# SwiGLU up-projection: three plain tiles and nineteen fast seven-product tiles per FFN, with the store, bank and counter schedule refitted

A Trainium2 kernel in raw Bass, reviewed for correctness before it was run.

## The reference

~~~python
import jax, jax.numpy as jnp
from jax import lax
import numpy as np
D_MODEL = 1024
BATCH = 1
SEQ = 1024
DEPTH = 1
MEM_LEN = 256
RW_HEADS = 8
RW_HEAD_DIM = 64
RW_WIDTH = RW_HEADS * RW_HEAD_DIM
DECAY_LORA = 64
AAA_LORA = 64
GATE_LORA = 128
RW_COLS = 3 * RW_WIDTH + DECAY_LORA + AAA_LORA + GATE_LORA
GN_EPS = 64e-5
ML_HEADS = 4
ML_HEAD_DIM = 128
ML_WIDTH = ML_HEADS * ML_HEAD_DIM
ML_CONV = 4
ML_CHUNK = 64
ML_COLS = 4 * ML_WIDTH + 2 * ML_HEADS
ML_NORM_EPS = 1e-6
IN_COLS = RW_COLS + ML_COLS + 2 * D_MODEL
D_FF = 2816
FFN_HALF = 0.5
XA_HEADS = 4
XA_HEAD_DIM = D_MODEL // XA_HEADS
NORM_EPS = 1e-5
kernel_name = "hybrid_rwkv7_mlstm_macaron_memxattn"
def _split(z, sizes):
    idx = np.cumsum(sizes)[:-1].tolist()
    return jnp.split(z, idx, axis=-1)
def _shift(u, j):
    if j == 0:
        return u
    return jnp.pad(u[:, :-j], ((0, 0), (j, 0), (0, 0)))
def _rmsnorm(x, g):
    xf = x.astype(jnp.float32)
    r = xf * lax.rsqrt(jnp.mean(xf * xf, axis=-1, keepdims=True) + NORM_EPS)
    return (r * g.astype(jnp.float32)).astype(x.dtype)
def _swiglu(h, w_gate, w_up, w_down):
    return (jax.nn.silu(h @ w_gate) * (h @ w_up)) @ w_down
def _causal_conv(u, w, b):
    out = b
    for j in range(ML_CONV):
        out = out + w[j] * _shift(u, j)
    return out
def _rwkv7_scan(r, decay, k, v, kk, kka):
    bsz, _, nh, n = r.shape
    def step(state, xs):
        r_t, w_t, k_t, v_t, kk_t, b_t = xs
        sa = jnp.einsum('bhvk,bhk->bhv', state, -kk_t)
        state = (state * w_t[:, :, None, :] + sa[..., None] * b_t[:, :, None, :]
                 + v_t[..., None] * k_t[:, :, None, :])
        return state, jnp.einsum('bhvk,bhk->bhv', state, r_t)
    xs = tuple(jnp.moveaxis(t, 1, 0) for t in (r, decay, k, v, kk, kka))
    init = jnp.zeros((bsz, nh, n, n), jnp.float32)
    _, y = lax.scan(step, init, xs)
    return jnp.moveaxis(y, 0, 1)
def _mlstm_chunkwise(q, k, v, i_pre, f_pre):
    bsz, seq, nh, dk = q.shape
    dv = v.shape[-1]
    nc, cl = seq // ML_CHUNK, ML_CHUNK
    def chunks(t):
        t = t.astype(jnp.float32).reshape((bsz, nc, cl, nh) + t.shape[3:])
        return jnp.moveaxis(t, 3, 1)
    q = chunks(q) * (dk ** -0.5)
    k, v = chunks(k), chunks(v)
    ig = chunks(i_pre)
    b = jnp.cumsum(jax.nn.log_sigmoid(chunks(f_pre)), axis=-1)
    b_end = b[..., -1]
    log_w_end = b_end[..., None] - b + ig
    m_chunk = jnp.max(log_w_end, axis=-1)
    w_end = jnp.exp(log_w_end - m_chunk[..., None])
    c_chunk = jnp.einsum('bhcl,bhclv,bhclk->bhcvk', w_end, v, k)
    n_chunk = jnp.einsum('bhcl,bhclk->bhck', w_end, k)
    def step(carry, xs):
        c, n, m = carry
        be, mc, cc, nck = xs
        m_new = jnp.maximum(be + m, mc)
        dec = jnp.exp(be + m - m_new)
        sc = jnp.exp(mc - m_new)
        c_new = dec[..., None, None] * c + sc[..., None, None] * cc
        n_new = dec[..., None] * n + sc[..., None] * nck
        return (c_new, n_new, m_new), (c, n, m)
    init = (jnp.zeros((bsz, nh, dv, dk), jnp.float32),
            jnp.zeros((bsz, nh, dk), jnp.float32),
            jnp.zeros((bsz, nh), jnp.float32))
    xs = tuple(jnp.moveaxis(t, 2, 0) for t in (b_end, m_chunk, c_chunk, n_chunk))
    _, (c_prev, n_prev, m_prev) = lax.scan(step, init, xs)
    c_prev = jnp.moveaxis(c_prev, 0, 2)
    n_prev = jnp.moveaxis(n_prev, 0, 2)
    m_prev = jnp.moveaxis(m_prev, 0, 2)
    causal = jnp.tril(jnp.ones((cl, cl), dtype=bool))
    log_d = jnp.where(causal, b[..., :, None] - b[..., None, :] + ig[..., None, :], -jnp.inf)
    log_inter = b + m_prev[..., None]
    m_row = jnp.maximum(log_inter, jnp.max(log_d, axis=-1))
    p = jnp.exp(log_d - m_row[..., None]) * jnp.einsum('bhcsk,bhcrk->bhcsr', q, k)
    w_inter = jnp.exp(log_inter - m_row)
    num = (jnp.einsum('bhcsr,bhcrv->bhcsv', p, v)
           + w_inter[..., None] * jnp.einsum('bhcvk,bhcsk->bhcsv', c_prev, q))
    den = jnp.sum(p, axis=-1) + w_inter * jnp.einsum('bhck,bhcsk->bhcs', n_prev, q)
    h = num / jnp.maximum(jnp.abs(den), jnp.exp(-m_row))[..., None]
    return jnp.moveaxis(h, 1, 3).reshape(bsz, seq, nh, dv)
def _token_mix(h, w_in, rw_mu, rw_w0, rw_w2, rw_a0, rw_a2, rw_g2, rw_k_k, rw_k_a, rw_r_k,
               rw_gn_w, rw_gn_b, ml_conv_w, ml_conv_b, ml_i_b, ml_f_b, ml_norm,
               w_up_rw, w_up_ml, w_out):
    bsz, seq, _ = h.shape
    f32 = jnp.float32
    z = h @ w_in
    z_rw, z_ml, z_gate = _split(z, [RW_COLS, ML_COLS, 2 * D_MODEL])
    z_rw = z_rw + (_shift(z_rw, 1) - z_rw) * rw_mu
    r, k, v, w_d, a_d, g_d = _split(z_rw, [RW_WIDTH] * 3 + [DECAY_LORA, AAA_LORA, GATE_LORA])
    w_raw = (rw_w0 + jnp.tanh(w_d) @ rw_w2).astype(f32)
    decay = jnp.exp(-jnp.exp(-jax.nn.softplus(-w_raw) - 0.5))
    a = jax.nn.sigmoid((rw_a0 + a_d @ rw_a2).astype(f32))
    g = (jax.nn.sigmoid(g_d) @ rw_g2).astype(f32)
    def heads(t):
        return t.astype(f32).reshape(bsz, seq, RW_HEADS, RW_HEAD_DIM)
    kf = k.astype(f32)
    kk = heads(kf * rw_k_k)
    kk = kk / jnp.maximum(jnp.linalg.norm(kk, axis=-1, keepdims=True), 1e-12)
    k_mod = heads(kf * (1.0 + (a - 1.0) * rw_k_a))
    r_h, v_h, a_h, w_h = heads(r), heads(v), heads(a), heads(decay)
    y = _rwkv7_scan(r_h, w_h, k_mod, v_h, kk, kk * a_h)
    mu = jnp.mean(y, axis=-1, keepdims=True)
    var = jnp.mean(jnp.square(y - mu), axis=-1, keepdims=True)
    gn_w = rw_gn_w.astype(f32).reshape(RW_HEADS, RW_HEAD_DIM)
    gn_b = rw_gn_b.astype(f32).reshape(RW_HEADS, RW_HEAD_DIM)
    y = (y - mu) * lax.rsqrt(var + GN_EPS) * gn_w + gn_b
    y = y + jnp.sum(r_h * k_mod * rw_r_k, axis=-1, keepdims=True) * v_h
    y_rw = y.reshape(bsz, seq, RW_WIDTH) * g
    q2, k2, v2, o2, i_pre, f_pre = _split(z_ml, [ML_WIDTH] * 4 + [ML_HEADS] * 2)
    qk = jax.nn.silu(_causal_conv(jnp.concatenate([q2, k2], axis=-1), ml_conv_w, ml_conv_b))
    q2, k2 = _split(qk, [ML_WIDTH, ML_WIDTH])
    def mh(t):
        return t.reshape(bsz, seq, ML_HEADS, ML_HEAD_DIM)
    hm = _mlstm_chunkwise(mh(q2), mh(k2), mh(v2), i_pre + ml_i_b, f_pre + ml_f_b)
    mu = jnp.mean(hm, axis=-1, keepdims=True)
    var = jnp.mean(jnp.square(hm - mu), axis=-1, keepdims=True)
    hm = ((hm - mu) * lax.rsqrt(var + ML_NORM_EPS)).reshape(bsz, seq, ML_WIDTH)
    y_ml = hm * ml_norm.astype(f32) * jax.nn.sigmoid(o2.astype(f32))
    g_a, g_b = _split(z_gate, [D_MODEL, D_MODEL])
    dt = h.dtype
    merged = (jax.nn.sigmoid(g_a) * (y_rw.astype(dt) @ w_up_rw)
              + jax.nn.sigmoid(g_b) * (y_ml.astype(dt) @ w_up_ml))
    return merged @ w_out
def _memory_attention(hq, hm, wq, wkv, wo):
    bsz, seq, _ = hq.shape
    mlen = hm.shape[1]
    q = (hq @ wq).reshape(bsz, seq, XA_HEADS, XA_HEAD_DIM)
    k, v = _split(hm @ wkv, [D_MODEL, D_MODEL])
    k = k.reshape(bsz, mlen, XA_HEADS, XA_HEAD_DIM)
    v = v.reshape(bsz, mlen, XA_HEADS, XA_HEAD_DIM)
    s = jnp.einsum('bshd,bmhd->bhsm', q, k).astype(jnp.float32) * (XA_HEAD_DIM ** -0.5)
    p = jax.nn.softmax(s, axis=-1).astype(hq.dtype)
    o = jnp.einsum('bhsm,bmhd->bshd', p, v).reshape(bsz, seq, D_MODEL)
    return o @ wo
def setup_inputs(seed: int = 0) -> dict:
    key = jax.random.key(seed)
    ks = iter(jax.random.split(key, 64))
    d = D_MODEL
    def nrm(shape, scale):
        return jax.random.normal(next(ks), (DEPTH,) + shape, jnp.float32) * scale
    def gain(shape):
        return 1.0 + 0.05 * jax.random.normal(next(ks), (DEPTH,) + shape, jnp.float32)
    def unif(shape, lo, hi):
        return jax.random.uniform(next(ks), (DEPTH,) + shape, jnp.float32, lo, hi)
    return {
        "x": jax.random.normal(next(ks), (BATCH, SEQ, d), jnp.float32),
        "mem": jax.random.normal(next(ks), (BATCH, MEM_LEN, d), jnp.float32),
        "ffn1_norm": gain((d,)),
        "ffn1_w_gate": nrm((d, D_FF), d ** -0.5),
        "ffn1_w_up": nrm((d, D_FF), d ** -0.5),
        "ffn1_w_down": nrm((D_FF, d), D_FF ** -0.5),
        "mix_norm": gain((d,)),
        "w_in": nrm((d, IN_COLS), d ** -0.5),
        "rw_mu": unif((RW_COLS,), 0.0, 1.0),
        "rw_w0": unif((RW_WIDTH,), -4.0, 1.0),
        "rw_w2": nrm((DECAY_LORA, RW_WIDTH), 0.5 * DECAY_LORA ** -0.5),
        "rw_a0": nrm((RW_WIDTH,), 0.1),
        "rw_a2": nrm((AAA_LORA, RW_WIDTH), AAA_LORA ** -0.5),
        "rw_g2": nrm((GATE_LORA, RW_WIDTH), GATE_LORA ** -0.5),
        "rw_k_k": 0.85 + nrm((RW_WIDTH,), 0.05),
        "rw_k_a": gain((RW_WIDTH,)),
        "rw_r_k": nrm((RW_HEADS, RW_HEAD_DIM), 0.1),
        "rw_gn_w": gain((RW_WIDTH,)),
        "rw_gn_b": nrm((RW_WIDTH,), 0.01),
        "ml_conv_w": nrm((ML_CONV, 2 * ML_WIDTH), ML_CONV ** -0.5),
        "ml_conv_b": nrm((2 * ML_WIDTH,), 0.01),
        "ml_i_b": unif((ML_HEADS,), -2.0, 0.0),
        "ml_f_b": unif((ML_HEADS,), 3.0, 6.0),
        "ml_norm": gain((ML_WIDTH,)),
        "w_up_rw": nrm((RW_WIDTH, d), RW_WIDTH ** -0.5),
        "w_up_ml": nrm((ML_WIDTH, d), ML_WIDTH ** -0.5),
        "w_out": nrm((d, d), d ** -0.5),
        "xa_norm": gain((d,)),
        "mem_norm": gain((d,)),
        "xa_wq": nrm((d, d), d ** -0.5),
        "xa_wkv": nrm((d, 2 * d), d ** -0.5),
        "xa_wo": nrm((d, d), d ** -0.5),
        "ffn2_norm": gain((d,)),
        "ffn2_w_gate": nrm((d, D_FF), d ** -0.5),
        "ffn2_w_up": nrm((d, D_FF), d ** -0.5),
        "ffn2_w_down": nrm((D_FF, d), D_FF ** -0.5),
        "final_norm": 1.0 + 0.05 * jax.random.normal(next(ks), (d,), jnp.float32),
    }
def reference(x, mem, ffn1_norm, ffn1_w_gate, ffn1_w_up, ffn1_w_down, mix_norm, w_in,
              rw_mu, rw_w0, rw_w2, rw_a0, rw_a2, rw_g2, rw_k_k, rw_k_a, rw_r_k, rw_gn_w, rw_gn_b,
              ml_conv_w, ml_conv_b, ml_i_b, ml_f_b, ml_norm, w_up_rw, w_up_ml, w_out,
              xa_norm, mem_norm, xa_wq, xa_wkv, xa_wo,
              ffn2_norm, ffn2_w_gate, ffn2_w_up, ffn2_w_down, final_norm):
    for l in range(DEPTH):
        x = x + FFN_HALF * _swiglu(_rmsnorm(x, ffn1_norm[l]), ffn1_w_gate[l], ffn1_w_up[l], ffn1_w_down[l])
        x = x + _token_mix(_rmsnorm(x, mix_norm[l]), w_in[l], rw_mu[l], rw_w0[l], rw_w2[l], rw_a0[l],
                           rw_a2[l], rw_g2[l], rw_k_k[l], rw_k_a[l], rw_r_k[l], rw_gn_w[l], rw_gn_b[l],
                           ml_conv_w[l], ml_conv_b[l], ml_i_b[l], ml_f_b[l], ml_norm[l],
                           w_up_rw[l], w_up_ml[l], w_out[l])
        x = x + _memory_attention(_rmsnorm(x, xa_norm[l]), _rmsnorm(mem, mem_norm[l]),
                                  xa_wq[l], xa_wkv[l], xa_wo[l])
        x = x + FFN_HALF * _swiglu(_rmsnorm(x, ffn2_norm[l]), ffn2_w_gate[l], ffn2_w_up[l], ffn2_w_down[l])
    return _rmsnorm(x, final_norm)
_drawn_inputs = setup_inputs
def setup_inputs(seed=0):
    import zlib
    import numpy as np
    out = dict(_drawn_inputs(seed))
    spreads = {}
    factors = {'rw_w2': 5.193,
     'rw_a0': 5.178,
     'rw_k_k': 8.0,
     'rw_k_a': 4.004,
     'rw_gn_w': 4.241,
     'rw_gn_b': 8.0,
     'ml_conv_b': 8.0,
     'ml_i_b': 8.0,
     'ml_norm': 4.173,
     'xa_norm': 8.0,
     'mem_norm': 7.798,
     'ffn2_norm': 2.974}
    for name, (base, spread) in spreads.items():
        noise = np.random.default_rng([zlib.crc32(name.encode()), seed]).standard_normal(out[name].shape)
        drawn = base * np.exp(spread * noise) if base else spread * noise
        out[name] = __import__('jax').numpy.asarray(drawn.astype(out[name].dtype))
    for name, factor in factors.items():
        out[name] = (out[name] * factor).astype(out[name].dtype)
    return out
~~~

## The kernel before

This version passed the check below.

Parts that the change does not touch are left out, as marked.

~~~python
from contextlib import ExitStack, nullcontext
import numpy as np
import concourse.bass as bass
from concourse import mybir
P = 128
D = 1024
T = 1024
KD = D // P
HALF = 512
NHALF = T // HALF
MEM = 256
FF = 2816
FFC = FF // P
FFK = FFC // 2
PLAIN = 2
FAST = FFC - PLAIN
PLAIN_AT = (1, 43)
SEG = 128
NSEG = T // SEG
NH = 8
HD = 64
RC = 4
MH = 4
XH = 4
RW_UNITS = 14
ML_UNITS = 16
LEVELS = 7
DEC = SEG + 1
EPS = 1e-5
GN_EPS = 64e-5
ML_EPS = 1e-6
KAPPA = float(np.exp(-0.5)) / 2
ML_SCALE = P ** -0.5
XA_SCALE = (D // XH) ** -0.5
ALU = mybir.AluOpType
ACT = mybir.ActivationFunctionType
F32 = mybir.dt.float32
F32R = mybir.dt.float32r
U32 = mybir.dt.uint32
AX_X = mybir.AxisListType.X
C_ID, C_ONES, C_HONES, C_LOW, C_UP, C_UPEQ, C_LEV = (n * P for n in range(7))
C_ADD = C_LEV + LEVELS * P
C_RST = C_ADD + P
C_SEL = C_RST + RC * DEC
C_RSC = C_SEL + MH * P
C_EPS = C_RSC + 1
NCONST = C_EPS + 1
CONSTS = 2
VECS = [("ffn1_norm", 8), ("mix_norm", 8), ("xa_norm", 8), ("mem_norm", 8), ("ffn2_norm", 8), ("final_norm", 8),
# ... lines 50 to 52 left out
VCOL = {}
NVEC = 0
# ... lines 55 to 57 left out
class Steps:
    def __init__(self, sem, names):
        self.sem, self.names, self.n = sem, names, len(names)
        self.where = {name: k + 1 for k, name in enumerate(names)}
        self.next = 0
        assert len(self.where) == self.n
# ... lines 64 to 69 left out
L_PE, L_ACT, L_POOL = ["lora"], ["th", "ad", "tw", "ta", "gt"], ["kkr", "sq"]
N_PE, N_ACT, N_DVE = ["ss"], ["lnn", "rinv"], ["ssc", "n1", "n2", "rin", "kk"]
SETS = ("a", "b")
MASKED = 4
LATE = {5: ["Mu"], 6: ["Mv"]}
F_PE = (["bonus", "aT", "vT", "kT", "bT", "A"] + [f"A0{x}" for x in SETS]
# ... lines 76 to 78 left out
F_ACT = (["P", "Pi", "atok", "vtok", "ktok", "btok"] + [f"Ar{x}" for x in SETS]
         + [f"{y}{n}{x}" for n in range(1, LEVELS) for x in SETS for y in ("Wc", "Tc")] + ["Tc", "W1c", "gev", "Zc"])
F_DVE = (["dec", "scan", "hend", "cc", "gs", "av", "gu", "kmod", "kka",
          "alpha", "beta", "bv", "pend"] + [y for x in SETS for y in (f"am0{x}", f"A{x}")] + ["U0a", "U0b"]
         + [y for n in range(1, LEVELS) for y in [f"U{n}a", f"U{n}b"] + LATE.get(n, [])] + ["Q", "S0s", "B", "Uf"])
F_POOL = ["rk", "rkb", "kap", "rho"] + [f"am{n}{x}" for n in range(1, MASKED + 1) for x in SETS]
B_PE = ["U", "Y", "dS", "mean", "var"]
B_ACT = ["Un", "Y0", "Y1", "lnv", "rsv"]
B_DVE = ["dS", "S", "yc", "ve", "g1", "g2", "g3"]
B_POOL = ["bvb", "ysq", "y1", "y2", "y3", "y4"]
M_PE = ["kT", "vT", "S", "num", "dC", "yT"]
M_ACT = ["E", "nm", "ktok", "vtok", "D", "lnv", "rsv"]
M_DVE = ["qe", "P", "dneg", "dmax", "rec", "hm", "st", "C", "mv", "g1", "g2", "g3", "yn", "y1"]
M_POOL = ["arg", "kw", "dec"]
PROD = ["P1", "P6", "P5", "P2", "P7", "P3"]
T_DVE = ["d1", "d3", "d2", "d4", "l1", "l3", "l2", "l4"]
ST_DVE = ["V", "g0", "U3", "c12", "g1", "c22", "c21", "m", "a0", "a1"]
WL_POOL = ["S1", "S2", "S3", "S4", "l1", "l2", "l3", "l4", "l5", "l6"]
XQ_ACT = ["q"]
XP_PE, XP_ACT, XP_DVE = ["S"], ["e"], ["mx", "nmx", "r", "p"]
XO_PE, XO_ACT, XO_DVE = ["T", "O"], ["pt0", "pt1", "hi"], ["lo"]
ROWS_SEQ, ROWS_ACT, FINAL_SEQ = 15, 3, 50
ROWS_END = ROWS_SEQ + 17
def layer_kernel(nc, a, out):
    ctx = ExitStack()
    sems = {}
    def sem(name):
        if name not in sems:
            sems[name] = ctx.enter_context(nc.semaphore(name))
        return sems[name]
    def dram(name, shape):
        return nc.dram_tensor(name, shape, F32, kind="Internal").ap()
# ... lines 111 to 147 left out
    ROW = 4 * T
# ... lines 149 to 223 left out
    AL = mix("AL", (P, 2, NH, SEG), F32R)
# ... lines 225 to 249 left out
    KB = 1024
# ... lines 251 to 257 left out
    G = [nc.alloc_psum_tensor(f"G{n}", [P, NHALF, HALF], F32) for n in range(4)]
# ... lines 259 to 332 left out
    ACT_STEPS = (xs_act, t_act, d_act, nsq_act, nh_act, mh_act, sp_act, mg_act, n_act, l_act, f_act, b_act, m_act, xq_act, xp_act, xo_act)
    DVE_STEPS = (t_dve, d_dve, dn_dve, nsq_dve, nh_dve, mh_dve, rp_dve, cv_dve, sp_dve, mg_dve, n_dve, f_dve, b_dve, m_dve, xp_dve, xo_dve)
    PE_STEPS = (dn_pe, n_pe, l_pe, f_pe, b_pe, m_pe, xp_pe, xo_pe)
    POOL_STEPS = (l_pool, f_pool, b_pool, m_pool)
    MIX_FREE = 1
    LAST = NSEG - 1
# ... lines 339 to 368 left out
    def loop(eng, n):
        return eng.Fori(0, n) if n > 1 else nullcontext(0)
    def pipelined(eng, iteration, ahead=None):
        if ahead:
            ahead(0)
            iteration(0, True, False)
            with eng.Fori(1, NSEG - 1) as i:
                iteration(i, True, True)
            iteration(NSEG - 1, True, True, more=False)
        else:
            iteration(0, True, False)
            with eng.Fori(1, NSEG) as i:
                iteration(i, True, True)
        iteration(NSEG, False, True)
    def pairs_of(g):
        return g[:, :, 0:2 * (SEG + 1)].rearrange("p b (h v) -> p b h v", h=2)
    def next_ffn(c):
        c.fast += FAST
        c.tile += 4
        c.ffn += 1
# ... lines 389 to 399 left out
    def _(sp):
# ... lines 401 to 408 left out
            if front:
                sp.wait_ge(*m_act.at("D", i - 1))
                cols = bass.ds(i * SEG, SEG)
                sp.dma_start(ab[:], rows_d[0:2, :, cols].unsqueeze(0).to_broadcast([P, 2, MH, SEG])).then_inc(rows_in, 16)
                if back:
                    sp.dma_start(tk[:], rows_d[2:4, :, cols].rearrange("k h t -> t k h"),
                                 allow_slow_non_contiguous=True).then_inc(rows_in, 16)
                sp.wait_ge(*m_dve.at("y1", i - 1))
                sp.dma_start(zm[:], segment(zml_d, i)).then_inc(zm_in, 16)
            if not back:
                sp.dma_start(uraw[:, 0, :], a["up"][0]).then_inc(raw_in[u0 % 2], 16)
        def mixers_io():
            sp.wait_ge(phase_end, 3 * MIX_FREE)
            sp.wait_ge(rows_out, 4 * 16)
            pipelined(sp, iteration)
            sp.wait_ge(*f_pe.at("gate", LAST))
            sp.wait_ge(*f_dve.at("S0s", LAST))
        c = Count()
        def store_a(p):
            sp.dma_start(a_d[p], s0[:]).then_inc(a_out, 16)
        def ffn_up(names, u0, load):
            for u in range(2 * PLAIN):
                load((u0 + u) % 2, names[u % 2], u // 2, u0 + u)
            def pair(q):
                for n, name in enumerate(names):
                    u = u0 + 2 * PLAIN + n
                    load(u % 2, name, q + PLAIN, q * 2 + u)
            free = PLAIN_AT[c.ffn]
            for p in range(PLAIN):
                pair(p)
                sp.wait_ge(dve_free, free + p + 1 + credit)
                store_a(p)
            with sp.Fori(PLAIN, FAST - 1) as q:
                pair(q)
                sp.wait_ge(*st_dve.at("a1", q + (c.fast - PLAIN)))
                store_a(q)
            pair(FAST - 1)
            sp.wait_ge(a_out, (c.ffn * FFC + FAST - 1) * 16)
            sp.wait_ge(*t_dve.at("d4", c.tile + 3))
            sp.dma_start(draw0[:], a_d[0:2].rearrange("k p t -> p k t")).then_inc(d_in[0], 16)
            sp.wait_ge(*st_dve.at("a1", c.fast + FAST - 1 - PLAIN))
            store_a(FAST - 1)
        def ffn_down(name, u0, load):
            last, lo = c.fast + FAST - 1, c.ffn * 2 * FFK
            parked = a["x"] if c.ffn == 0 else x_park
            def pair(v):
                j = v % FFK
                dst = draw[v % 2] if v else draw0
                sp.dma_start(dst[:], a_d[2 * j:2 * j + 2].rearrange("k p t -> p k t")).then_inc(d_in[v % 2], 16)
            for v in range(2):
                load((u0 + v) % 2, name, v, u0 + v)
            sp.wait_ge(*st_dve.at("a1", last - 1))
            store_a(FFC - 2)
            sp.wait_ge(a_out, (c.ffn * FFC + FFC - 1) * 16)
            sp.wait_ge(*st_pe.at("P7", last))
            pair(1)
            sp.wait_ge(*st_dve.at("a1", last))
            store_a(FFC - 1)
            sp.wait_ge(a_out, (c.ffn * FFC + FFC) * 16)
            sp.wait_ge(unit_used, u0 + credit)
            for v in range(2, 2 * FFK):
                load((u0 + v) % 2, name, v, u0 + v)
                sp.wait_ge(*d_dve.at("lo", lo + v - 2))
                pair(v)
                if v in reload:
                    k = reload.index(v)
# ... lines 475 to 477 left out
        for names, n, tiles, first, u0 in runs():
# ... lines 479 to 493 left out
            rounds = 1 if m % 2 == 0 or n == 1 else 2
            with loop(sp, n // rounds) as i:
                for r in range(rounds):
                    for j, name in enumerate(names):
                        o = r * m + j
                        load((u0 + o) % 2, name, i * rounds + (r + first), i * (rounds * m) + (u0 + o))
    @block.gpsimd
    def _(pool):
        pool.sem_inc(split_made, credit)
        pool.sem_inc(hi_made, credit)
        for s in POOL_STEPS:
            pool.sem_inc(s.sem, s.n)
        pool.sem_inc(wl_pool.sem, 2 * wl_pool.n)
        tt = nc.gpsimd.tensor_tensor
        def copies(col, n=NH):
# ... lines 509 to 522 left out
        def iteration(i, front, back, more=True):
            F, B, M = f_pool, b_pool, m_pool
# ... lines 525 to 608 left out
        for names, n, tiles, first, u0 in runs():
# ... lines 610 to 633 left out
            if names[0] in ("wd1", "wd2"):
                pool.wait_ge(*st_pe.at("P6", c.fast + FAST - 1))
                split(u0 % 2, u0, u0 // 2 + 1, 4)
                split((u0 + 1) % 2, u0 + 1, (u0 + 1) // 2 + 1)
# ... lines 638 to 668 left out
    def _(pe):
# ... lines 670 to 695 left out
        def act_bank(n):
            pe.wait_ge(act_free, n + (credit - 1))
        def dve_bank(n):
            pe.wait_ge(dve_free, n + (credit - 1))
        def pairs(n, first, body):
            if first:
# ... lines 702 to 732 left out
        def norm_chunk(t):
            pe.wait_ge(*nh_dve.at(f"l{t % 2}", c.norm + t // 2))
        def fast_pair(q, s, k, held):
            it = q + c.fast
            a_, b_, c_, d_ = fast_banks(s)
            slots = fast_slots(k)
# ... lines 739 to 746 left out
            def tokens(t, h):
                return [x[:, t:t + 4, h * HALF:(h + 1) * HALF] for x in (hhi, hlo)]
            pe.wait_ge(*held)
            pe.wait_ge(*wl_pool.at("l1", it))
            pe.wait_ge(*st_dve.at("g0", it - 2))
            block(0, a_, *tokens(0, 0), True).then_inc(*st_pe.sig("P1"))
            pe.wait_ge(*wl_pool.at("l2", it))
            pe.wait_ge(*st_dve.at("U3", it - 2))
            pe.wait_ge(*t_dve.at("l2", c.tile + 3))
            block(1, b_, T2[:, 0], T2[:, 1], True).then_inc(*st_pe.sig("P6"))
            pe.wait_ge(*wl_pool.at("l3", it))
            pe.wait_ge(*st_dve.at("c12", it - 2))
            block(2, c_, T1[:, 0], T1[:, 1], True).then_inc(*st_pe.sig("P5"))
            pe.wait_ge(*wl_pool.at("l4", it))
            pe.wait_ge(*st_act.at("s1", it))
            block(3, a_, *tokens(4, 0), False).then_inc(*st_pe.sig("P2"))
            pe.wait_ge(*wl_pool.at("l5", it))
            pe.wait_ge(*st_dve.at("V", it))
            block(4, b_, T3[:, 0], T3[:, 1], False).then_inc(*st_pe.sig("P7"))
            pe.wait_ge(*wl_pool.at("l6", it))
            pe.wait_ge(*st_act.at("s5", it))
            block(5, c_, *tokens(4, 1), False).then_inc(*st_pe.sig("P3"))
            unit_ready(q * 2 + (c.unit + 1))
            pe.wait_ge(*st_dve.at("c21", it - 2))
            pe.wait_ge(*t_dve.at("l4", c.tile + 3))
            block(6, d_, T4[:, :, HALF:T], T4[:, :, 0:HALF], True).then_inc(unit_used, 2)
        def down():
            lo = c.ffn * 2 * FFK
            def part(bank, v, u, kt, h, start, stop, wh, wl):
                cols = slice(h * HALF, (h + 1) * HALF)
                def at(o):
                    return tile3(bank[:, h, :], u, kt * 4 + o, dh[v % 2][:, kt, cols], dl[v % 2][:, kt, cols], start, stop, wh, wl)
                return at
            def ready(v, at):
                unit_ready(at + c.unit)
                pe.wait_ge(*d_dve.at("lo", at + lo))
            def by_tile(v, at, start=False, stop=False, free=None):
                ready(v, at)
                for kt in range(2):
                    for o in range(4):
                        if free and kt == 0:
                            free(o)
                        for h in range(NHALF):
                            last = part(G[o], v, (c.unit + v) % 2, kt, h, start and kt == 0, stop and kt == 1, whi, wlo)(o)
                        if stop and kt == 1 and o < 3:
                            last.then_inc(*dn_pe.sig(f"o{o}"))
                last.then_inc(unit_used, 1)
            def first_free(o):
                if o == 0:
                    pe.wait_ge(*st_dve.at("c21", c.fast + FAST - 2))
                elif o >= 2:
                    pe.wait_ge(*st_dve.at("c21" if o == 3 else "U3", c.fast + FAST - 1))
            def second_free(o):
                pe.wait_ge(*dn_dve.at(f"o{o}", 2 * c.ffn))
            by_tile(0, 0, start=True, free=first_free)
            with pe.Fori(0, 4) as i:
                for v in (1, 2):
                    by_tile(v, i * 2 + v)
            by_tile(9, 9)
            by_tile(10, 10, stop=True)
            by_tile(11, 11, start=True, free=second_free)
            with pe.Fori(0, 4) as i:
                for v in (12, 13):
                    by_tile(v, i * 2 + v)
            ready(20, 20)
            ready(21, 21)
            for o in range(4):
                for h in range(NHALF):
                    for v in (20, 21):
                        for kt in range(2):
                            wh, wl, u = (whz, wlz, 0) if v == 20 else (whi, wlo, (c.unit + v) % 2)
                            last = part(G[o], v, u, kt, h, False, v == 21 and kt == 1, wh, wl)(o)
                if o < 3:
                    last.then_inc(*dn_pe.sig(f"o{o}"))
            last.then_inc(unit_used, 2)
            c.advance(unit=2 * FFK)
            pe.wait_ge(*dn_dve.at("o1", 2 * c.ffn + 1))
        def ffn(nt):
            k = c.unit % 2
            for r in range(PLAIN):
                act_bank(c.act + r)
                unit_ready(c.unit + 2 * r)
                product(bank_act(c.act + r), (c.unit + 2 * r) % 2, range(KD), hhi, hlo,
                        norm_chunk if r == 0 else None).then_inc(unit_used, 1)
                if r == 0:
                    norm(nt, T)
                    c.norm += 4
                dve_bank(c.dve + r)
                unit_ready(c.unit + 2 * r + 1)
                product(bank_dve(c.dve + r), (c.unit + 2 * r + 1) % 2, range(KD), hhi, hlo).then_inc(unit_used, 1)
            c.advance(unit=2 * PLAIN, act=PLAIN, dve=PLAIN)
            with pe.Fori(0, FAST // 2) as i:
                for s, held in enumerate(((act_free, c.act + credit), (dve_free, c.dve + credit))):
                    fast_pair(i * 2 + s, s, k, held)
            c.advance(unit=2 * FAST)
            down()
            next_ffn(c)
        def key_norms(i):
            pe.wait_ge(*l_pool.at("sq", i))
            nc.tensor.matmul(G[3][:, 1, :], con(C_HONES), flat(ksq[:]), start=True, stop=True).then_inc(*n_pe.sig("ss"))
        def first(i):
            ahead(i)
            key_norms(i)
        def ahead(i):
            pe.wait_ge(*f_dve.at("Q", i - 1))
            pe.wait_ge(*l_act.at("ad", i))
            for r in range(RC):
                nc.tensor.matmul(G[1][:, 0, r * P:(r + 1) * P], loraw[0:HD, 0, r * P:(r + 1) * P], lora[0:HD, :],
                                 start=True, stop=True)
                last = nc.tensor.matmul(G[1][:, 1, r * P:(r + 1) * P], loraw[HD:P, 0, r * P:(r + 1) * P],
                                        lora[HD:P, :], start=True, stop=True)
            last.then_inc(*l_pe.sig("lora"))
        def iteration(i, front, back, more=True):
            F, B, M = f_pe, b_pe, m_pe
            j = i - 1
            g0, g1, g2, m0, m1 = G[0], G[1], G[2], G[3][:, 0, :], G[3][:, 1, :]
# ... lines 863 to 872 left out
            def eight(dst, left, right):
# ... lines 874 to 876 left out
                return last
            def pair(h):
                return G[3][:, h // 2, h % 2 * (SEG + 1):(h % 2 + 1) * (SEG + 1)]
            def stay_awake(bank, n):
# ... lines 881 to 960 left out
            for e, x in enumerate(SETS):
                pe.wait_ge(*f_dve.at(f"am0{x}", i))
                pe.wait_ge(*f_dve.at(f"A{x}", i))
                four(g1, e, AL[:, 0], lambda n: idr[:, 0:P]).then_inc(*F.sig(f"A0{x}"))
            def mlstm(n):
                if n == 1:
# ... lines 967 to 997 left out
            for n in range(1, LEVELS):
                for e, x in enumerate(SETS):
# ... lines 1000 to 1002 left out
                    elif n == MASKED + 1:
                        pe.wait_ge(*f_act.at(f"Ar{x}", i))
                    four(g1, e, AL[:, n % 2] if n <= MASKED else Ar, lambda n: Ur[:, n, :]).then_inc(*F.sig(f"W{n}{x}"))
                    if n == 1 and e == 1:
                        pe.wait_ge(*b_dve.at("ve", j))
                    four(g2, e, Ur, lambda n: idr[:, 0:P]).then_inc(*F.sig(f"V{n}{x}"))
                if not back:
                    stay_awake(g0[:, 1, :], 2)
                pe.wait_ge(*f_act.at(f"Tc{n}a", i))
                four(g0, 0, Tr, lambda n: Wr[:, n, :]).then_inc(*F.sig(f"E{n}a"))
                mlstm(n)
                pe.wait_ge(*f_act.at(f"Tc{n}b", i))
                four(g0, 1, Tr, lambda n: Wr[:, n, :]).then_inc(*F.sig(f"E{n}b"))
            for e, x in enumerate(SETS):
                pe.wait_ge(*f_dve.at(f"U{LEVELS - 1}{x}", i))
# ... lines 1018 to 1163 left out
    def _(act):
# ... lines 1165 to 1193 left out
        def residual(gain, hi, park=False):
            def ready(k):
                act.wait_ge(dve_free, c.dve + k + 1 + credit)
            split_chunks(gain, hi, ready, park)
            c.advance(unit=KD, dve=KD)
# ... lines 1199 to 1217 left out
        def weight_hi(q, n, k):
            it = q + c.fast
            a11, a12, a21, a22 = (raw[:, m, h * HALF:(h + 1) * HALF] for m in (k, 1 - k) for h in range(2))
            x = (a11, Sw[:, 1, :], Sw[:, 0, :], a12, Sw[:, 2, :], Sw[:, 3, :], a22)[n - 1]
# ... lines 1222 to 1233 left out
        def scale_tile(t, gain):
            for n, row in enumerate((t, t + 4)):
                activation(xT[:, row, :], xT[:, row, :], ACT.Copy, scale=v1(gain, row)).then_inc(*xs_act.sig(f"x{n}"))
        def tile_hi(t):
            it = c.tile + t
            for n, dst, src in ((1, T1[:, 0, t], D1[:, t]), (3, T3[:, 0, t], D3[:, t]), (2, T2[:, 0, t], D2[:, t]),
                                (4, T4[:, t, HALF:T], xT[:, t, 0:HALF])):
                act.wait_ge(*t_dve.at(f"d{n}", it))
                activation(dst, src, ACT.Copy).then_inc(*t_act.sig(f"h{n}"))
        def plain_silu(r):
            act.wait_ge(act_free, c.act + r + 1 + credit)
            activation(s0[:], s0[:], ACT.Silu).then_inc(f_silu, 1)
        def fast_pair(q, s, k, more=True, down=None):
            it = q + c.fast
            a_, b_, c_, d_ = fast_banks(s)
            act.wait_ge(*st_pe.at("P1", it))
            act.wait_ge(*st_dve.at("U3", it - 1))
            activation(s1c[:], a_, ACT.Copy).then_inc(*st_act.sig("s1"))
            if more:
                weight_hi(q + 1, 1, k)
            act.wait_ge(*st_pe.at("P5", it))
            act.wait_ge(*st_dve.at("a1", it - 1))
            activation(s5c[:], c_, ACT.Copy).then_inc(*st_act.sig("s5"))
            if more:
                for n in range(2, 7):
                    weight_hi(q + 1, n, k)
            else:
                act.wait_ge(*st_pe.at("P6", it))
                down(0, 0)
            act.wait_ge(*st_dve.at("g1", it))
            activation(s0[:], s0[:], ACT.Silu).then_inc(*st_act.sig("silu"))
            if more:
                weight_hi(q + 1, 7, k)
            else:
                act.wait_ge(*st_pe.at("P5", it))
                down(1, 1)
        def ffn(own, gain, hi, nms, park=False):
            norm_root(nms, nrf[:])
            k = c.unit % 2
            act.wait_ge(*nh_dve.at("l1", c.norm - 1))
            if c.ffn:
                act.wait_ge(store, 2 * KD * 16)
            scale_tile(0, own)
            plain_silu(0)
            scale_tile(1, own)
            tile_hi(0)
            scale_tile(2, own)
            tile_hi(1)
            scale_tile(3, own)
            tile_hi(2)
            c.advance(unit=2 * PLAIN)
            act.wait_ge(unit_used, c.unit - 1 + credit)
            for n in range(1, 6):
                weight_hi(0, n, k)
            plain_silu(1)
            tile_hi(3)
            act.wait_ge(unit_used, c.unit + credit)
            for n in range(6, 8):
                weight_hi(0, n, k)
            c.advance(act=PLAIN, dve=PLAIN, a=PLAIN)
            first = c.unit + 2 * FAST
            turns = c.ffn * FFK + 1
            def down(v, at, turn=None):
                turn = v // 2 if turn is None else turn
                act.wait_ge(d_in[v % 2], (turn + turns) * 16)
                if not isinstance(at, int) or at >= 2:
                    act.wait_ge(unit_used, at + (first - 1 + credit))
                activation(dh[v % 2][:], (draw[v % 2] if not isinstance(at, int) or at else draw0)[:], ACT.Copy).then_inc(*d_act.sig("hi"))
            with act.Fori(0, FAST // 2 - 1) as i:
                for s in range(2):
                    fast_pair(i * 2 + s, s, k)
            fast_pair(FAST - 2, 0, k)
            fast_pair(FAST - 1, 1, k, False, down)
            c.advance(unit=2 * FAST)
            with act.Fori(1, FFK // 2) as i:
                for r in range(2):
                    down(r, i * 2 + r, i)
            down(10, 10)
            down(11, 11)
            down(12, 12)
            act.wait_ge(a_out, (c.ffn + 1) * FFC * 16)
            for k in range(4):
                act.wait_ge(*dn_dve.at(f"o{k}", 2 * c.ffn))
                split_chunk(k, gain, hi, park)
                down(13 + k, 13 + k)
            for v in range(17, 2 * FFK):
                down(v, v)
            for k in range(4, KD):
                act.wait_ge(*dn_dve.at(f"o{k - 4}", 2 * c.ffn + 1))
                split_chunk(k, gain, hi, park)
            split_done(gain)
            c.advance(unit=2 * FFK)
            next_ffn(c)
        def gates_and_memory(first, n, part):
            with loop(act, n) as i:
                for r, dst in enumerate((gates_d[0], gates_d[1])):
                    act.wait_ge(act_free, i * 2 + (c.act + r + 1 + credit))
                    activation(po[:, r, :], po[:, r, :], ACT.Sigmoid).then_inc(silu_made, 1)
                    act.wait_ge(silu_made, i * 2 + (3 * MH + 2 * first + r + 1 + 16))
                    store_z(dst[i + first], r, 0)
                    if part == "keys":
                        output_ready(i * 4 + (c.unit + 2 * r + 1))
                        act.wait_ge(kv_out[r], (i + (first + 1)) * 16)
                        activation(kst[:, r, :], bank_dve(c.dve + r)[:, 0, 0:MEM], ACT.Copy).then_inc(dve_free, 1)
                        act.wait_ge(dve_free, i * 2 + (c.dve + r + 1 + credit))
                        act.dma_start(k_d[i * 2 + r], kst[:, r, :]).then_inc(kv_out[r], 16)
                if part == "values":
                    v = first % 2
                    output_ready(i * 4 + (c.unit + 3))
                    act.wait_ge(kv_out[v], (RC + 1 + (first - RC) // 2) * 16)
                    activation(vst[:, v], bank_dve(c.dve)[:, :, 0:MEM], ACT.Copy).then_inc(dve_free, 1)
                    act.wait_ge(dve_free, c.dve + 1 + credit)
                    act.dma_start(v_d[first - RC], vst[:, v]).then_inc(kv_out[v], 16)
            c.advance(unit=4 * n, act=2 * n, dve=2 * n if part == "keys" else n, z=n)
# ... lines 1348 to 1351 left out
        def project_rw():
            with act.Fori(0, RW_UNITS // 2) as i:
                for r in range(2):
                    act.wait_ge(*rp_dve.at(f"m{r}", i))
                    store_z(zrw_d[i * 2 + r], r, 0)
            c.advance(unit=RW_UNITS, act=RW_UNITS, z=RW_UNITS // 2)
        def project_ml():
            with act.Fori(0, MH) as i:
                for r in range(2):
                    act.wait_ge(*cv_dve.at(f"t3{r}", i))
# ... lines 1362 to 1366 left out
            for i in range(MH // 2):
                for r in range(2):
                    act.wait_ge(act_free, i * 2 + (c.act + r + 1 + credit))
                    store_z(zml_d[i * 2 + (2 * MH + r)], r, 0)
                if i == 0:
# ... lines 1372 to 1374 left out
            for i in range(MH // 2):
                for r in range(2):
                    act.wait_ge(act_free, i * 2 + (c.act + r + 1 + credit))
                    activation(po[:, r, :], po[:, r, :], ACT.Sigmoid).then_inc(silu_made, 1)
                    act.wait_ge(silu_made, i * 2 + (2 * MH + r + 1 + 16))
# ... lines 1380 to 1383 left out
            c.advance(unit=1, act=1)
            act.wait_ge(act_free, c.act + credit)
            act.dma_start(ifr[:], ifs[0:MH, :]).then_inc(x_in, 16)
            act.dma_start(grow[:], ifs[MH:2 * MH, :]).then_inc(x_in, 16)
# ... lines 1388 to 1437 left out
        def iteration(i, front, back, more=True):
            F, B, M = f_act, b_act, m_act
# ... lines 1440 to 1621 left out
    def _(dve):
# ... lines 1623 to 1652 left out
        def residual(scale, gain, hi, lo, t, loaded=None):
            def ready(k):
# ... lines 1655 to 1657 left out
                x_ = xT[:, k, :]
                stt(x_, flat(bank_dve(c.dve + k)[:]), scale, x_, ALU.mult, ALU.add).then_inc(dve_free, 1)
                dve.wait_ge(dve_free, c.dve + k + 1 + credit)
            split_chunks(gain, hi, lo, t, ready)
            c.advance(unit=KD, dve=KD)
# ... lines 1663 to 1708 left out
        def stored(n):
            dve.wait_ge(a_out, n * 16)
        def plain_gate(r):
            output_ready(c.unit + 2 * r)
            if r:
                stored(c.ffn * FFC + r)
            tt(s0[:], flat(bank_act(c.act + r)[:]), nrf[:], ALU.mult).then_inc(act_free, 1)
        def plain_up(r):
            dve.wait_ge(f_silu, c.a + r + 1)
            tt(s0[:], s0[:], nrf[:], ALU.mult).then_inc(f_scaled, 1)
            output_ready(c.unit + 2 * r + 1)
            dve.wait_ge(f_scaled, c.a + r + 1)
            tt(s0[:], s0[:], flat(bank_dve(c.dve + r)[:]), ALU.mult).then_inc(dve_free, 1)
        def fast_pair(q, s, between=None):
            it, S = q + c.fast, st_dve
            a_, b_, c_, d_ = fast_banks(s)
            low, high = slice(0, HALF), slice(HALF, T)
# ... lines 1726 to 1728 left out
            dve.wait_ge(*st_pe.at("P2", it))
            stored(q + (c.ffn * FFC + PLAIN))
            tt(s0[:, low], a_, nrf[:, low], ALU.mult).then_inc(*S.sig("g0"))
            if between:
                between()
            dve.wait_ge(*st_pe.at("P7", it))
            tt(U3t[:], b_, s1c[:], ALU.add).then_inc(*S.sig("U3"))
            dve.wait_ge(*st_pe.at("P3", it))
            dve.wait_ge(*S.at("V", it))
            tt(s0[:, high], c_, Vt[:], ALU.add).then_inc(*S.sig("c12"))
            dve.wait_ge(*S.at("c12", it))
            tt(s0[:, high], s0[:, high], nrf[:, high], ALU.mult).then_inc(*S.sig("g1"))
            dve.wait_ge(*st_act.at("s5", it))
            tt(s5c[:], U3t[:], s5c[:], ALU.add).then_inc(*S.sig("c22"))
            output_ready(q * 2 + (c.unit + 1))
            dve.wait_ge(*S.at("c22", it))
            tt(U3t[:], U3t[:], d_, ALU.subtract).then_inc(*S.sig("c21"))
            dve.wait_ge(*st_act.at("silu", it))
            tt(s0[:], s0[:], nrf[:], ALU.mult).then_inc(*S.sig("m"))
            dve.wait_ge(*S.at("m", it))
            tt(s0[:, low], s0[:, low], U3t[:], ALU.mult).then_inc(*S.sig("a0"))
            tt(s0[:, high], s0[:, high], s5c[:], ALU.mult).then_inc(*S.sig("a1"))
        def ffn(gain, hi, lo, nt, nms, nt_next, loads):
            norm_root(T, nms, nrf[:], nt)
            assert c.dve == PLAIN_AT[c.ffn], c.dve
            plain_gate(0)
            tile_sums(0)
            tile_sums(1)
            plain_up(0)
            tile_sums(2)
            plain_gate(1)
            tile_sums(3)
            plain_up(1)
            c.advance(unit=2 * PLAIN, act=PLAIN, dve=PLAIN, a=PLAIN)
            base = c.ffn * 2 * FFK
            def down(v, at):
                src = draw0 if isinstance(at, int) and at == 0 else draw[v % 2]
                dve.wait_ge(*d_act.at("hi", at + base))
                tt(dl[v % 2][:], src[:], dh[v % 2][:].bitcast(F32), ALU.subtract).then_inc(*d_dve.sig("lo"))
            with dve.Fori(0, FAST // 2 - 1) as i:
                for s in range(2):
                    fast_pair(i * 2 + s, s)
            fast_pair(FAST - 2, 0)
            fast_pair(FAST - 1, 1, lambda: down(0, 0))
            c.advance(unit=2 * FAST)
            down(1, 1)
            with dve.Fori(1, FFK // 2) as i:
                for r in range(2):
                    down(r, i * 2 + r)
            down(10, 10)
            down(11, 11)
            def output(k):
                o, turn = k % 4, k // 4
                if o < 3:
                    dve.wait_ge(*dn_pe.at(f"o{o}", 2 * c.ffn + turn))
                else:
                    output_ready(c.unit + (2 * FFK - 1 if turn else FFK - 1))
                dve.wait_ge(xc_in[k], loads * 16)
                x_ = xT[:, k, :]
                stt(x_, flat(G[o][:]), 0.5, x_, ALU.mult, ALU.add).then_inc(*dn_dve.sig(f"o{o}"))
            for k in range(4):
                output(k)
            step(nc.vector.memset(nt_next, 0.0))
            for k in range(4):
                down(12 + k, 12 + k)
                dve.wait_ge(*dn_dve.at("o3", 2 * c.ffn))
                split_chunk(k, gain, hi, lo, nt_next)
            for v in range(16, 2 * FFK):
                down(v, v)
            for k in range(4, KD):
                output(k)
# ... lines 1800 to 1807 left out
        def project_rw():
            with dve.Fori(0, RW_UNITS // 2) as i:
                for r in range(2):
                    output_ready(i * 2 + (c.unit + r))
                    dve.wait_ge(*rp_dve.at(f"m{r}", i - 1))
                    evacuate(stg[:, r, 3:3 + T], c.act + r).then_inc(*rp_dve.sig(f"s{r}"))
                    dve.wait_ge(*rp_dve.at(f"s{r}", i))
                    dve.sem_inc(act_free, 1)
                    tt(pd[:, r, :], stg[:, r, 2:2 + T], stg[:, r, 3:3 + T], ALU.subtract).then_inc(*rp_dve.sig(f"d{r}"))
                    dve.wait_ge(*rp_dve.at(f"d{r}", i))
# ... lines 1818 to 1821 left out
        def project_ml():
            with dve.Fori(0, MH) as i:
                for r in range(2):
                    output_ready(i * 2 + (c.unit + r))
# ... lines 1826 to 1829 left out
                    dve.wait_ge(*cv_dve.at(f"s{r}", i))
                    dve.sem_inc(act_free, 1)
                    dve.wait_ge(silu_made, i * 2 + 16)
                    ts(pd[:, r, :], stg[:, r, 3:3 + T], w("conv_w0"), w("conv_b"), ALU.mult,
# ... lines 1834 to 1839 left out
            def values(n):
                with loop(dve, n) as i:
                    for r in range(2):
                        output_ready(i * 2 + (c.unit + r))
                        dve.wait_ge(z_out[r], (i + (c.z + 1)) * 16)
                        evacuate(po[:, r, :], c.act + r).then_inc(act_free, 1)
                c.advance(unit=2 * n, act=2 * n, z=n)
            values(1)
# ... lines 1848 to 1851 left out
            output_ready(c.unit)
            evacuate(ifs[:], c.act).then_inc(act_free, 1)
            c.advance(unit=1, act=1)
        def project_gates(first, n):
            with loop(dve, n) as i:
                for r in range(2):
                    output_ready(i * 4 + (c.unit + 2 * r))
                    dve.wait_ge(z_out[r], (i + (c.z + 1)) * 16)
                    evacuate(po[:, r, :], c.act + r).then_inc(act_free, 1)
            c.advance(unit=4 * n, act=2 * n, z=n)
            c.advance(dve=2 * max(0, min(first + n, RC) - first) + max(0, first + n - max(first, RC)))
# ... lines 1863 to 1895 left out
        def iteration(i, front, back, more=True):
            F, B, M = f_dve, b_dve, m_dve
# ... lines 1898 to 2103 left out
        def merge():
            S = mg_dve
# ... lines 2106 to 2170 left out
        def queries(first, n):
            for k in range(first, first + n):
                output_ready(c.unit)
                tt(qT[:, k, :], flat(bank_act(c.act)[:]), nrx[:], ALU.mult).then_inc(act_free, 1)
                c.advance(unit=1, act=1)
        queries(0, KD)
# ... lines 2177 to 2206 left out
def kernel(**inputs):
# ... lines 2208 to 2252 left out
    aps = {n: nc.dram_tensor(f"in_{n}", v.shape, F32, kind="ExternalInput").ap() for n, v in arrays.items()}
    out = nc.dram_tensor("out", [KD, P, T], F32, kind="ExternalOutput").ap()
# ... lines 2255 to 2258 left out
~~~

## The change

Each FFN has 22 hidden tiles. The change computes three of them by the plain gate/up products instead of two, so the DVE tile sums and ACT tile copies for the seven-product scheme are spread over more plain work. FAST becomes 19, so the last fast tile runs on the first bank set. The store schedule, the bank hand-over to the down projection and the engine loops are refitted, and one padding step on `act_free` and `dve_free` keeps bank parity even.

~~~diff
--- before.py
+++ after.py
@@ -11,11 +11,11 @@
 MEM = 256
 FF = 2816
 FFC = FF // P
 FFK = FFC // 2
-PLAIN = 2
+PLAIN = 3
 FAST = FFC - PLAIN
-PLAIN_AT = (1, 43)
+PLAIN_AT = (1, 45)
 SEG = 128
 NSEG = T // SEG
 NH = 8
 HD = 64
@@ -426,29 +426,34 @@
         c = Count()
         def store_a(p):
             sp.dma_start(a_d[p], s0[:]).then_inc(a_out, 16)
         def ffn_up(names, u0, load):
-            for u in range(2 * PLAIN):
+            free = PLAIN_AT[c.ffn] + credit
+            def plain(u):
                 load((u0 + u) % 2, names[u % 2], u // 2, u0 + u)
             def pair(q):
                 for n, name in enumerate(names):
                     u = u0 + 2 * PLAIN + n
                     load(u % 2, name, q + PLAIN, q * 2 + u)
-            free = PLAIN_AT[c.ffn]
+            for u in range(2 * PLAIN - 1):
+                plain(u)
             for p in range(PLAIN):
-                pair(p)
-                sp.wait_ge(dve_free, free + p + 1 + credit)
+                sp.wait_ge(dve_free, free + p + 1)
                 store_a(p)
-            with sp.Fori(PLAIN, FAST - 1) as q:
+                if p == 0:
+                    plain(2 * PLAIN - 1)
+                if p < 2:
+                    pair(p)
+            with sp.Fori(2, FAST - 1) as q:
                 pair(q)
-                sp.wait_ge(*st_dve.at("a1", q + (c.fast - PLAIN)))
-                store_a(q)
+                sp.wait_ge(*st_dve.at("a1", q + (c.fast - 2)))
+                store_a(q + (PLAIN - 2))
             pair(FAST - 1)
-            sp.wait_ge(a_out, (c.ffn * FFC + FAST - 1) * 16)
+            sp.wait_ge(a_out, (c.ffn * FFC + FFC - 3) * 16)
             sp.wait_ge(*t_dve.at("d4", c.tile + 3))
             sp.dma_start(draw0[:], a_d[0:2].rearrange("k p t -> p k t")).then_inc(d_in[0], 16)
-            sp.wait_ge(*st_dve.at("a1", c.fast + FAST - 1 - PLAIN))
-            store_a(FAST - 1)
+            sp.wait_ge(*st_dve.at("a1", c.fast + FAST - 3))
+            store_a(FFC - 3)
         def ffn_down(name, u0, load):
             last, lo = c.fast + FAST - 1, c.ffn * 2 * FFK
             parked = a["x"] if c.ffn == 0 else x_park
             def pair(v):
@@ -791,12 +796,12 @@
                         if stop and kt == 1 and o < 3:
                             last.then_inc(*dn_pe.sig(f"o{o}"))
                 last.then_inc(unit_used, 1)
             def first_free(o):
-                if o == 0:
+                if o == 2:
                     pe.wait_ge(*st_dve.at("c21", c.fast + FAST - 2))
-                elif o >= 2:
-                    pe.wait_ge(*st_dve.at("c21" if o == 3 else "U3", c.fast + FAST - 1))
+                elif o < 2:
+                    pe.wait_ge(*st_dve.at("c21" if o else "U3", c.fast + FAST - 1))
             def second_free(o):
                 pe.wait_ge(*dn_dve.at(f"o{o}", 2 * c.ffn))
             by_tile(0, 0, start=True, free=first_free)
             with pe.Fori(0, 4) as i:
@@ -834,12 +839,14 @@
                 dve_bank(c.dve + r)
                 unit_ready(c.unit + 2 * r + 1)
                 product(bank_dve(c.dve + r), (c.unit + 2 * r + 1) % 2, range(KD), hhi, hlo).then_inc(unit_used, 1)
             c.advance(unit=2 * PLAIN, act=PLAIN, dve=PLAIN)
+            held = (act_free, c.act + credit), (dve_free, c.dve + credit)
             with pe.Fori(0, FAST // 2) as i:
-                for s, held in enumerate(((act_free, c.act + credit), (dve_free, c.dve + credit))):
-                    fast_pair(i * 2 + s, s, k, held)
-            c.advance(unit=2 * FAST)
+                for s in range(2):
+                    fast_pair(i * 2 + s, s, k, held[s])
+            fast_pair(FAST - 1, 0, k, held[0])
+            c.advance(unit=2 * FAST, act=1, dve=1)
             down()
             next_ffn(c)
         def key_norms(i):
             pe.wait_ge(*l_pool.at("sq", i))
@@ -1278,33 +1285,33 @@
             scale_tile(1, own)
             tile_hi(0)
             scale_tile(2, own)
             tile_hi(1)
+            plain_silu(1)
             scale_tile(3, own)
             tile_hi(2)
+            tile_hi(3)
             c.advance(unit=2 * PLAIN)
             act.wait_ge(unit_used, c.unit - 1 + credit)
             for n in range(1, 6):
                 weight_hi(0, n, k)
-            plain_silu(1)
-            tile_hi(3)
+            plain_silu(2)
             act.wait_ge(unit_used, c.unit + credit)
             for n in range(6, 8):
                 weight_hi(0, n, k)
-            c.advance(act=PLAIN, dve=PLAIN, a=PLAIN)
+            c.advance(act=PLAIN + 1, dve=PLAIN + 1, a=PLAIN)
             first = c.unit + 2 * FAST
             turns = c.ffn * FFK + 1
             def down(v, at, turn=None):
                 turn = v // 2 if turn is None else turn
                 act.wait_ge(d_in[v % 2], (turn + turns) * 16)
                 if not isinstance(at, int) or at >= 2:
                     act.wait_ge(unit_used, at + (first - 1 + credit))
                 activation(dh[v % 2][:], (draw[v % 2] if not isinstance(at, int) or at else draw0)[:], ACT.Copy).then_inc(*d_act.sig("hi"))
-            with act.Fori(0, FAST // 2 - 1) as i:
+            with act.Fori(0, FAST // 2) as i:
                 for s in range(2):
                     fast_pair(i * 2 + s, s, k)
-            fast_pair(FAST - 2, 0, k)
-            fast_pair(FAST - 1, 1, k, False, down)
+            fast_pair(FAST - 1, 0, k, False, down)
             c.advance(unit=2 * FAST)
             with act.Fori(1, FFK // 2) as i:
                 for r in range(2):
                     down(r, i * 2 + r, i)
@@ -1752,25 +1759,28 @@
             norm_root(T, nms, nrf[:], nt)
             assert c.dve == PLAIN_AT[c.ffn], c.dve
             plain_gate(0)
             tile_sums(0)
+            plain_up(0)
             tile_sums(1)
-            plain_up(0)
+            plain_gate(1)
             tile_sums(2)
-            plain_gate(1)
+            plain_up(1)
             tile_sums(3)
-            plain_up(1)
-            c.advance(unit=2 * PLAIN, act=PLAIN, dve=PLAIN, a=PLAIN)
+            plain_gate(2)
+            plain_up(2)
+            dve.sem_inc(act_free, 1)
+            dve.sem_inc(dve_free, 1)
+            c.advance(unit=2 * PLAIN, act=PLAIN + 1, dve=PLAIN + 1, a=PLAIN)
             base = c.ffn * 2 * FFK
             def down(v, at):
                 src = draw0 if isinstance(at, int) and at == 0 else draw[v % 2]
                 dve.wait_ge(*d_act.at("hi", at + base))
                 tt(dl[v % 2][:], src[:], dh[v % 2][:].bitcast(F32), ALU.subtract).then_inc(*d_dve.sig("lo"))
-            with dve.Fori(0, FAST // 2 - 1) as i:
+            with dve.Fori(0, FAST // 2) as i:
                 for s in range(2):
                     fast_pair(i * 2 + s, s)
-            fast_pair(FAST - 2, 0)
-            fast_pair(FAST - 1, 1, lambda: down(0, 0))
+            fast_pair(FAST - 1, 0, lambda: down(0, 0))
             c.advance(unit=2 * FAST)
             down(1, 1)
             with dve.Fori(1, FFK // 2) as i:
                 for r in range(2):
~~~

## The check

The check is the build for the chip, then a run in the instruction-level simulator with its race detector on. The run must end, and the outputs must be finite and agree with the reference within bounds. The ways it can end:

A. it passes
B. a data race: two accesses to the same memory (SBUF, PSUM or DRAM) that nothing orders, a PSUM bank conflict among them
C. a semaphore race: a wait that different increments can meet, or an increment or clear that is not ordered with a wait and can change what the wait sees
D. deadlock or hang: instructions wait on each other for ever, whether the build finds the cycle, the simulator stops, or the run times out
E. NaN or inf turns up in an output or on the way
F. wrong values: finite, but they differ from the reference by more than the check allows
G. a read of memory that was never written or still holds another tile's data, or an access out of bounds
H. the build refuses the kernel: no space, an operand or instruction that the hardware rules do not allow, or a check of the builder such as low-precision accumulation
I. the chip stops the program with an error

## The review, before the run

**Store schedule (SP).** Fast tile q now makes chunk q+3.
- The loop `sp.Fori(2, FAST - 1)` covers q = 2..17. It waits for `a1` at q-2 and stores chunk q+1, so chunks 3..18 go out.
- With the three plain chunks that is 19 stores, and the wait is `(c.ffn * FFC + FFC - 3) * 16`, also 19.
- Then `a1` at FAST-3 = 16 releases chunk 19. `ffn_down` stores 20 after `a1` of 17 and 21 after `a1` of 18. All agree.
- DVE `stored(q + (c.ffn * FFC + PLAIN))` asks for q+3 stores before `s0` is overwritten, which is correct.

**Load/store deadlock.** Closed.
- `plain(5)` and `pair(0)` need only plain units up to 3 consumed, and unit 3 needs no store.
- `pair(1)` needs `weight_hi(0, 7)`, which follows `plain_silu(2)`, `plain_gate(2)` and `stored(2)`. `store_a(1)` is issued before `pair(1)`.
- `pair(18)` needs g0 of tile 16, which needs 19 stores; those are issued.

**ACT against DVE in the plain phase.** Closed. `tile_hi(1)` precedes `plain_silu(1)`, and `tile_sums(1)` precedes `plain_gate(1)`. The `tile_hi` copies that `tile_sums(2)` and `tile_sums(3)` need follow `plain_gate(1)`.

**Bank hand-over to the down projection.** Tile 18 is on set 0 and tile 17 on set 1. `first_free` now waits `U3` of 18 for G[0], `c21` of 18 for G[1] and `c21` of 17 for G[2] and G[3]. This mirrors the old rule, where the last tile was on set 1. Nothing in those waits depends on later PE work.

**Trip counts.** PE, ACT and DVE each run nine trips of two plus one tail tile, which is 19. `weight_hi(18, ...)` is made by ACT in tile 17 with `more` true. Units stay at 6 + 38 = 44, so weight-slot parity is unchanged. The Pool loops are not visible; they appear to take PLAIN and FAST by name and do not need s.

**Counter bases.** Each FFN adds 3+1 to `act_free` and `dve_free` instead of 2. The second base therefore moves from 43 to 45, and the DVE assert checks it.

**Least trusted place: the padding increments.** DVE runs `plain_up(2)`, whose last instruction is `tt(s0[:], s0[:], flat(bank_dve(...)), ALU.mult).then_inc(dve_free, 1)`. It is followed at once by `dve.sem_inc(act_free, 1)` and `dve.sem_inc(dve_free, 1)`, with no wait between.

The Trainium skill's PSUM page says sequencer-only semaphore operations follow dispatch of earlier engine instructions, not their completion. The bare `dve_free` step can therefore land while that multiply is still running.

Numbers for FFN 0, leaving out credit:
- The base is 1, and `plain_up(0)` and `plain_up(1)` bring it to 3.
- The multiply of `plain_up(2)` should bring it to 4, then the padding to 5.
- With the padding first, 4 is reached without the multiply.

Among the waits that ask for exactly 4 are these two:
- SP `sp.wait_ge(dve_free, free + p + 1)` with p = 2 then issues `store_a(2)`. It would read `s0` while DVE writes it.
- PE `held[1] = (dve_free, c.dve + credit)` guards tile 1 writing G[2] and G[3]. The multiply may still be reading one of them.

Other work may usually delay SP and PE past the multiply, but no wait makes that an order. The existing `project_rw` code has `dve.wait_ge(*rp_dve.at(f"s{r}", i))` before its `dve.sem_inc(act_free, 1)`; no equivalent exists here.

The `act_free` padding is safe. `plain_up(2)` waits on `f_silu`, which ACT raises only after `plain_gate(2)` has counted.

**Numerics.** A tile moved from the seven-product form to the plain form should not lose accuracy. `f_silu` and `f_scaled` both advance by 3, matching `a=PLAIN`.

A 27, B 16, C 45, D 5, E 1, F 2, G 1, H 2, I 1.

Forecast: C

## The result

The version failed with a semaphore race.

~~~text
SemaphoreRace: SP (I-229) waits for semaphore $126 dve_free >= 68, which can be met by DVE (I-9894) (incremented it to 68) and also by DVE (I-9896) (incremented it to 69): on hardware the wait may pass after either.
~~~

## The repair

A later version passed the same check. Against the failing version:

~~~diff
--- before.py
+++ after.py
@@ -1762,19 +1762,21 @@
             tile_sums(0)
             plain_up(0)
             tile_sums(1)
             plain_gate(1)
             tile_sums(2)
             plain_up(1)
             tile_sums(3)
             plain_gate(2)
             plain_up(2)
+            dve.wait_ge(act_free, c.act + PLAIN + credit)
             dve.sem_inc(act_free, 1)
+            dve.wait_ge(dve_free, c.dve + PLAIN + credit)
             dve.sem_inc(dve_free, 1)
             c.advance(unit=2 * PLAIN, act=PLAIN + 1, dve=PLAIN + 1, a=PLAIN)
             base = c.ffn * 2 * FFK
             def down(v, at):
                 src = draw0 if isinstance(at, int) and at == 0 else draw[v % 2]
                 dve.wait_ge(*d_act.at("hi", at + base))
                 tt(dl[v % 2][:], src[:], dh[v % 2][:].bitcast(F32), ALU.subtract).then_inc(*d_dve.sig("lo"))
             with dve.Fori(0, FAST // 2) as i:
                 for s in range(2):
~~~

## Why

**The fault.** At the end of the plain phase, DVE counts `dve_free` twice with no wait between the two counts.

- The first count hangs on the multiply that ends `plain_up(2)`: `tt(s0[:], s0[:], flat(bank_dve(c.dve + r)[:]), ALU.mult).then_inc(dve_free, 1)`. It lands when the multiply completes.
- The second is the new padding step `dve.sem_inc(dve_free, 1)`. It is a bare semaphore instruction with no data operand and no wait between it and the multiply. It stands behind `dve.sem_inc(act_free, 1)` only, which orders nothing with the multiply.

The padding can therefore land while the multiply still runs. The semaphore then shows the value that belongs to the multiply, although the multiply has not finished.

**The arithmetic.** `assert c.dve == PLAIN_AT[c.ffn]` fixes the base at 1 in the first FFN.

- SP computes `free = PLAIN_AT[c.ffn] + credit` and waits `sp.wait_ge(dve_free, free + p + 1)` before `store_a(p)`. For p = 2 that is 4 + credit.
- The multiply of `plain_up(2)` is meant to bring the count to 4 + credit, and the padding to 5 + credit.
- With a credit of 64 these are the 68 and 69 of the message.

DVE I-9894 and I-9896 lie two apart, which leaves room for one instruction. That fits multiply, `act_free` padding, `dve_free` padding. The wait for 68 can be met after either increment, and that is what the tool reports.

The definition of `credit` is not printed. A credit of 20 would place the same wait in the second FFN. The low number I-229 on SP fits the first FFN. The mechanism is the same in both.

The waits for p = 0 and p = 1 do not have this problem. `plain_gate(r)` runs `stored(c.ffn * FFC + r)` for r of 1 and 2, so SP has passed the earlier wait and stored before DVE goes on to the next `dve_free` count. Nothing of this kind stands between `plain_up(2)` and the padding. The previous version had no padding step at this point.

**The repair.** The line that removes the fault is `dve.wait_ge(dve_free, c.dve + PLAIN + credit)` in front of `dve.sem_inc(dve_free, 1)`. At that point `c.dve` is not yet advanced, so the wait asks for the same value as SP, 68. DVE issues the padding only after the multiply's own increment has landed. Value 69 then implies that 68 was reached by the multiply, and SP's wait proves that `s0` is complete. This is a real order, so it cures the fault and does not merely quiet the check. The repaired version passed.

The other line, `dve.wait_ge(act_free, c.act + PLAIN + credit)`, has nothing to do with the printed message. By the code that order already existed. `plain_up(2)` waits `f_silu`. ACT raises `f_silu` in `plain_silu(2)` only after `act.wait_ge(act_free, c.act + r + 1 + credit)`, which needs the count of `plain_gate(2)`. No run with only the `dve_free` wait is printed, so whether the checker would also have objected to the `act_free` padding is not settled.

PE asks for the same value through `held[1]`, `(dve_free, c.dve + credit)`. The tool names only SP, so whether it would have gone on to object to PE's wait is not settled either.

## On a chip

The PSUM page of the Trainium skill says that semaphore operations run on the sequencer, which waits only for earlier instructions to be dispatched, so the padding could land before the multiply ends. If SP is already at its wait, it could then start `store_a(2)` while DVE still writes `s0`, and the third chunk in `a_d` could hold partly unfinished values. How often the timing would allow it is not shown.

## The review in hindsight

The review forecast C, and the run agrees. The deciding step was to read the padding directly after the multiply, "with no wait between", and then to look for waits that ask for exactly the value between the two counts. It found SP's p = 2 wait, which fits the one in the message: its 4, without credit, is 68 if credit is 64. The contrast with `project_rw`, where a DVE wait precedes `dve.sem_inc(act_free, 1)`, pointed at the cure that the repair uses. Its argument that the `act_free` padding is safe follows from the code shown.

One claim is too strong: "Other work may usually delay SP and PE past the multiply, but no wait makes that an order". It holds for SP. Before tile 1, PE runs tile 0, whose fifth product waits `pe.wait_ge(*st_dve.at("V", it))`. DVE makes that V in `fast_pair` (its line seems to be among those left out), after `plain_up(2)` in its program, so PE comes later through its own wait. The forecast did not need the PE case.

## What to carry to other kernels

When a bare semaphore increment is added to keep a counter's parity or base, look at the last increment of that counter that is tied to an engine instruction. Unless a wait or an explicit drain orders the bare step after that increment, the bare step can land first and stand in for it. Then search for every wait that the early step could satisfy, beginning with those on exactly that value. In the repaired version a wait by the incrementing engine on the same counter, just before the bare step, gives that order; check that such a wait asks for the value of the last tied increment.
